# Transformer block with two SwiGLU layers, attention, convolution, gated embedding, normalisation

A Trainium2 kernel in Tile, and a series of changes to it. Each change is traced through the code, then its result is given.

The kernel streams fp32 weights through six "raw" slots and splits each tile into a high and a low float32r part ("whi", "wlo", six slots each). `mm3` forms every product from three PE matmuls into PSUM tags "pa", "pb", "mm" and "tr", two slots each. In the two feed-forward layers `drive` prepares items ahead while at most `HELD = 6` splits are held, and runs them first in, first out. Plain `unit_items` products are interleaved there with `Pair` items, which form two gate blocks by a seven-product scheme. Small follow-up work sits as closures in `queue` and is popped by `pump`; the framework orders data accesses and slot reuse, and `drive` adds a program-order chain per engine.

## The inputs

The reference program's inputs, by name, type and shape:

~~~text
x: float32 [1, 256, 2048]
p: float32 [1, 1, 256, 256]
ffn1_norm: float32 [1, 2048]
ffn1_wg: float32 [1, 2048, 5632]
ffn1_wu: float32 [1, 2048, 5632]
ffn1_wd: float32 [1, 5632, 2048]
mix_norm: float32 [1, 2048]
w_in: float32 [1, 2048, 6144]
rpb: float32 [1, 8, 15, 31]
conv_w: float32 [1, 3, 1024]
conv_b: float32 [1, 1024]
attn_out_norm: float32 [1, 1024]
conv_out_norm: float32 [1, 1024]
w_out: float32 [1, 2048, 2048]
ffn2_norm: float32 [1, 2048]
ffn2_wg: float32 [1, 2048, 5632]
ffn2_wu: float32 [1, 2048, 5632]
ffn2_wd: float32 [1, 5632, 2048]
ple_norm: float32 [1, 2048]
ple_w_gate: float32 [1, 2048, 2048]
ple_w_proj: float32 [1, 256, 2048]
final_norm: float32 [2048]
~~~

## The kernel

This version passes the check below.

~~~python
from collections import deque
from contextlib import ExitStack
from functools import partial
import concourse.bass as bass
import concourse.tile as tile
from concourse import mybir
from concourse.masks import make_identity
from concourse._compat import with_exitstack
F32 = mybir.dt.float32
F32R = mybir.dt.float32r
BF16 = mybir.dt.bfloat16
AF = mybir.ActivationFunctionType
ALU = mybir.AluOpType
AX = mybir.AxisListType
PSUM = bass.MemoryType.PSUM
P = 128
D = 2048
DFF = 5632
KT = D // P
NC = D // 512
SEQ = 256
EPS = 1e-6
SCALE = 128.0 ** -0.5
NWARM = 9
COL = dict(ffn1=0, mix=16, ffn2=32, ple=48, attn=64, conv=72, cb=80, cw=88)
NCOL = 112
@with_exitstack
def block_kernel(ctx, tc, x, xT, pT, cols, fin, bias, mask,
                 wg1, ws1, wu1, wd1, win, wout, wg2, ws2, wu2, wd2, wpg, wpp, out):
    nc = tc.nc
    cpool = ctx.enter_context(tc.tile_pool(name="const", bufs=1))
    wpool = ctx.enter_context(tc.tile_pool(name="weights", bufs=1))
    work = ctx.enter_context(tc.tile_pool(name="work", bufs=2))
    small = ctx.enter_context(tc.tile_pool(name="small", bufs=4))
    psum = ctx.enter_context(tc.tile_pool(name="psum", bufs=2, space=PSUM))
    def act(out, in_, func=AF.Copy, **kw):
        nc.scalar.activation(out=out, in_=in_, func=func, **kw)
    stt = nc.vector.scalar_tensor_tensor
    tt = nc.vector.tensor_tensor
    def f(ap):
        return ap.bitcast(F32)
    col = cpool.tile([P, NCOL], F32, name="col")
    nc.sync.dma_start(out=col, in_=cols)
    ident = cpool.tile([P, P], F32, name="ident")
    make_identity(nc, ident)
    warm = cpool.tile([P, 1], F32, name="warm")
    nc.gpsimd.memset(warm, 1.0)
    act(warm, warm, AF.Silu)
    warm2 = work.tile([P, 512], BF16, tag="junk", name="warm2", bufs=1)
    nc.vector.memset(warm2, 0.0)
    wps = psum.tile([P, 512], F32, tag="tr", name="warm_ps")
    for i in range(NWARM):
        nc.tensor.matmul(wps, lhsT=warm2[:, 0:P], rhs=warm2, start=i == 0, stop=i == NWARM - 1)
    mhalf = cpool.tile([P, 8], F32, name="mhalf")
    nc.gpsimd.memset(mhalf, -0.5)
    h = [cpool.tile([P, D], F32, name=f"h{t}") for t in range(2)]
    aTh = [cpool.tile([P, 4, SEQ], F32R, name=f"aTh{c}") for c in range(4)]
    aTl = [cpool.tile([P, 4, SEQ], F32R, name=f"aTl{c}") for c in range(4)]
    banks = dict(wide=True, unit=0, tr=0)
    def tr_ps(name):
        banks["tr"] += 1
        tag = "pb" if banks["wide"] and banks["tr"] % 2 else "tr"
        return psum.tile([P, 512], F32, tag=tag, name=name)
    def unit_ps(name, wide=True):
        banks["unit"] += 1
        tag = "pa" if wide and banks["unit"] % 2 else "mm"
        return [psum.tile([P, 512], F32, tag=tag, name=f"{name}_{t}") for t in range(2)]
    def big(j, name):
        return (work.tile([P, 4, SEQ], F32R, tag=f"gh{j}", name=name + "h", bufs=1),
                work.tile([P, 4, SEQ], F32R, tag=f"gl{j}", name=name + "l", bufs=1))
    def wk(name):
        return work.tile([P, 512], F32, tag="wk", name=name, bufs=WK)
    WK = 10
    HELD = 6
    def raw_tile(name):
        return wpool.tile([P, 1024], F32, tag="raw", name=f"raw_{name}", bufs=6)
    def fetch(src, name):
        raw = raw_tile(name)
        nc.sync.dma_start(out=raw, in_=src)
        return raw
    def split(raw, name, parts=1):
        hi = wpool.tile([P, 1024], F32R, tag="whi", name=f"whi_{name}", bufs=HELD)
        lo = wpool.tile([P, 1024], F32R, tag="wlo", name=f"wlo_{name}", bufs=HELD)
        n = 1024 // parts
        for i in range(parts):
            sl = slice(i * n, (i + 1) * n)
            act(hi[:, sl], raw[:, sl])
            tt(out=lo[:, sl], in0=raw[:, sl], in1=f(hi[:, sl]), op=ALU.subtract)
        return hi, lo
    def mm3(ps, xh, xl, wh, wl, first, last):
        nc.tensor.matmul(ps, lhsT=xh, rhs=wh, start=first, stop=False)
        nc.tensor.matmul(ps, lhsT=xh, rhs=wl, start=False, stop=False)
        nc.tensor.matmul(ps, lhsT=xl, rhs=wh, start=False, stop=last)
    queue = deque()
    def pump(n=1):
        for _ in range(min(n, len(queue))):
            queue.popleft()()
    def products(ps, x, k, w, kk, last):
        for j in range(2):
            for t in range(2):
                tsl = slice(t * P, (t + 1) * P)
                mm3(ps[t], x[0][:, k + j, tsl], x[1][:, k + j, tsl],
                    w[0][:, j * 512:(j + 1) * 512], w[1][:, j * 512:(j + 1) * 512],
                    kk + j == 0, kk + j == last)
    def unit(w, n, name, lhs, flush_at=None):
        ps = unit_ps(name)
        ng = len(lhs)
        for g in range(ng):
            if g == flush_at:
                pump(len(queue))
            for s in range(2):
                nm = f"{name}_{g}_{s}"
                wt = split(fetch(w[n, g][:, s * 1024:(s + 1) * 1024], nm), nm)
                products(ps, lhs[g], 2 * s, wt, g * 4 + 2 * s, ng * 4 - 1)
                pump()
        return ps
    def unit_items(w, n, name, lhs, done, wide=False, early=None, late=None):
        st = {}
        ng = len(lhs)
        def prep(g, s):
            nm = f"{name}_{g}_{s}"
            src = w[n, g][:, s * 1024:(s + 1) * 1024]
            if early is not None:
                out = early(g, s, nm, src)
            else:
                out = split(fetch(src, nm), nm)
            if late is not None:
                late(g, s)
            return out
        def run(g, s, wt):
            if "ps" not in st:
                banks["wide"] = wide
                st["ps"] = unit_ps(name, wide)
            products(st["ps"], lhs[g], 2 * s, wt, g * 4 + 2 * s, ng * 4 - 1)
            pump()
            if g == ng - 1 and s == 1:
                done(st["ps"])
        for g in range(ng):
            for s in range(2):
                yield 1, partial(prep, g, s), partial(run, g, s)
    def drive(items):
        bb = nc.cur_bb.bb
        first = len(bb.instructions)
        held = 0
        todo = deque()
        def run_one():
            cost, data, run = todo.popleft()
            run(data)
            return cost
        for cost, prep, run in items:
            while held + cost > HELD:
                held -= run_one()
            todo.append((cost, prep() if prep is not None else None, run))
            held += cost
        while todo:
            run_one()
        prev = {}
        for ins in list(bb.instructions)[first:]:
            e = ins.engine
            if e in prev:
                tc.add_manual_dep(ins, prev[e], mybir.DependencyInfo(
                    mybir.DependencyClass.NoSync, mybir.DependencyReason.DATA),
                    reason="program order")
            prev[e] = ins.name
    aT = list(zip(aTh, aTl))
    def split_ps(ps, hi, lo):
        act(hi, ps)
        tt(out=lo, in0=ps, in1=f(hi), op=ALU.subtract)
    stats = {}
    nslot = {}
    def square_stat(which, i, t, o=None, n=512):
        if o is None:
            o = i * 512
        if (which, t) not in stats:
            stats[which, t] = small.tile([P, 5], F32, tag=f"ss{t}", name=f"ss_{which}_{t}", bufs=2)
            nslot[which, t] = 0
        nslot[which, t] += 1
        junk = work.tile([P, 512], F32, tag="junk", name=f"junk_{which}_{i}_{t}", bufs=1)
        act(junk[:, 0:n], h[t][:, o:o + n], AF.Square, accum_out=stats[which, t][:, i:i + 1])
    def rstd_of(which, only=None):
        nm = f"{which}_{only}"
        tsel = (0, 1) if only is None else (only,)
        n = len(tsel)
        s = small.tile([P, n], F32, tag="sm", name=f"sm_{nm}")
        for i, t in enumerate(tsel):
            nc.vector.tensor_reduce(out=s[:, i:i + 1], in_=stats[which, t][:, 0:nslot[which, t]],
                                    op=ALU.add, axis=AX.X)
        s2 = small.tile([P, n], F32, tag="sm2", name=f"sm2_{nm}")
        nc.vector.tensor_scalar(out=s2, in0=s, scalar1=1.0 / D, scalar2=EPS,
                                op0=ALU.mult, op1=ALU.add)
        r = small.tile([P, n], F32, tag="rstd", name=f"rstd_{nm}", bufs=4)
        nc.gpsimd.tensor_tensor(out=r, in0=s2, in1=mhalf[:, 0:n], op=ALU.pow)
        return r
    def next_aT(which, c, p):
        ps = tr_ps(f"trh_{which}_{c}_{p}")
        for kk in range(2):
            k = p * 2 + kk
            for t in range(2):
                nc.tensor.transpose(ps[:, kk * 256 + t * P:kk * 256 + (t + 1) * P],
                                    h[t][:, c * 512 + k * P:c * 512 + (k + 1) * P], ident)
        for kk in range(2):
            k = p * 2 + kk
            g = col[:, COL[which] + c * 4 + k:COL[which] + c * 4 + k + 1]
            act(aTh[c][:, k, :], ps[:, kk * 256:(kk + 1) * 256], scale=g)
            stt(out=aTl[c][:, k, :], in0=ps[:, kk * 256:(kk + 1) * 256], scalar=g,
                in1=f(aTh[c][:, k, :]), op0=ALU.mult, op1=ALU.subtract)
    def finish_chunk(which, c):
        for p in range(2):
            queue.append(partial(next_aT, which, c, p))
        if which == "ffn2" and c < 2:
            for p in range(2):
                queue.append(partial(factors, which, c, p))
        for t in range(2):
            square_stat(which, c, t)
    xraw = {}
    def load_xT(c, k0, n):
        if c not in xraw:
            xraw[c] = work.tile([P, 4, SEQ], F32, tag="y", name=f"xT_{c}", bufs=2)
        raw = xraw[c]
        nc.sync.dma_start(out=raw[:, k0:k0 + n, :],
                          in_=xT[c].rearrange("p (k s) -> p k s", k=4)[:, k0:k0 + n, :])
        for k in range(k0, k0 + n):
            g = col[:, c * 4 + k:c * 4 + k + 1]
            act(aTh[c][:, k, :], raw[:, k, :], scale=g)
            stt(out=aTl[c][:, k, :], in0=raw[:, k, :], scalar=g, in1=f(aTh[c][:, k, :]),
                op0=ALU.mult, op1=ALU.subtract)
    def load_x(g):
        if g in (1, 2):
            t = g - 1
            nc.sync.dma_start(out=h[t], in_=x[t * P:(t + 1) * P, :])
            for c in range(4):
                square_stat("ffn1", c, t)
    def transpose_pair(z, p, name):
        ps = tr_ps(f"{name}_{p}")
        for kk in range(2):
            for t in range(2):
                nc.tensor.transpose(ps[:, kk * 256 + t * P:kk * 256 + (t + 1) * P],
                                    z[t][:, (p * 2 + kk) * P:(p * 2 + kk + 1) * P], ident)
        return ps.rearrange("p (k s) -> p k s", k=2)
    def pair_major(z, p, name, dst):
        hi, lo = dst
        tp = transpose_pair(z, p, name)
        split_ps(tp, hi[:, 2 * p:2 * p + 2, :], lo[:, 2 * p:2 * p + 2, :])
    SF = []
    homes = dict(ffn1=("v", "g2", "g3", "y"), ffn2=("v", "y", "g2", "g3"))
    pairs = dict(v=("vh", "vl"), y=("y", "y"), g2=("gh2", "gl2"), g3=("gh3", "gl3"))
    def factors(nm, c, p, raw=None):
        if c == 0 and p == 0:
            del SF[:]
        if p == 0:
            tags = pairs[homes[nm][c]]
            SF.append([work.tile([P, 4, 2, P], F32R, tag=tags[i], name=f"{nm}s{'hl'[i]}{c}",
                                 bufs=2 if tags[i] == "y" else 1) for i in range(2)])
        sh, sl = SF[c]
        a = wk(f"{nm}sa{c}_{p}")
        k = 2 * p
        if raw is None:
            tt(out=a, in0=f(aTh[c][:, k:k + 2, :].rearrange("p k s -> p (k s)")),
               in1=f(aTl[c][:, k:k + 2, :].rearrange("p k s -> p (k s)")), op=ALU.add)
        else:
            for i in range(2):
                act(a[:, i * SEQ:(i + 1) * SEQ], raw[:, k + i, :],
                    scale=col[:, c * 4 + k + i:c * 4 + k + i + 1])
        a11, a21, a12, a22 = [a[:, i * P:(i + 1) * P] for i in range(4)]
        v = wk(f"{nm}sv{c}_{p}").rearrange("p (i s) -> p i s", i=4)
        tt(out=v[:, 0], in0=a21, in1=a22, op=ALU.subtract)
        tt(out=v[:, 2], in0=a21, in1=a11, op=ALU.subtract)
        tt(out=v[:, 1], in0=a22, in1=v[:, 2], op=ALU.subtract)
        tt(out=v[:, 3], in0=a12, in1=v[:, 1], op=ALU.subtract)
        act(sh[:, :, p], v)
        tt(out=sl[:, :, p], in0=v, in1=f(sh[:, :, p]), op=ALU.subtract)
    def aux(i, k):
        c, j = k // 2, k % 2
        return SF[c][0][:, i - 1, j, :], SF[c][1][:, i - 1, j, :]
    def quad(r, o, k):
        c, j = k // 2, (k % 2) * 2 + o
        return aTh[c][:, j, r * P:(r + 1) * P], aTl[c][:, j, r * P:(r + 1) * P]
    class Pair:
        def __init__(self, nm, w, i, gate):
            self.nm, self.w, self.i, self.gate = f"{nm}s{i}", w, i, gate
        def mm(self, q, x, w, k):
            xh, xl = x
            mm3(self.q[q], xh, xl, w[0], w[1], k == 0, k == 7)
        def prep(self, n):
            nm = f"{self.nm}_{n}"
            w = self.w[self.i]
            if n < 8:
                r = [fetch(w[n, h_], f"{nm}_{h_}") for h_ in range(2)]
                b12, b21, b11, b22 = [r[h_][:, j * 512:(j + 1) * 512]
                                      for h_ in range(2) for j in range(2)]
                tt(out=b12, in0=b12, in1=b22, op=ALU.add)
                tt(out=b11, in0=b12, in1=b11, op=ALU.add)
                tt(out=b22, in0=b11, in1=b21, op=ALU.add)
                return [split(r[h_], f"{nm}_{h_}") for h_ in range(2)]
            k0 = 2 * (n - 8)
            rs = [fetch(w[k0, 1], f"{nm}_0"), fetch(w[k0 + 1, 1], f"{nm}_1")]
            t1 = raw_tile(f"{nm}_t")
            nc.sync.dma_start(out=t1.rearrange("p (k c) -> p k c", k=2),
                              in_=w[k0:k0 + 2, 0, :, 0:512].rearrange("k p c -> p k c"))
            us = [split(rs[d], f"{nm}_{d}") for d in range(2)]
            for d in range(2):
                sl = slice(d * 512, (d + 1) * 512)
                tt(out=t1[:, sl], in0=t1[:, sl], in1=rs[d][:, 0:512], op=ALU.add)
            return us + [split(t1, f"{nm}_t")]
        def run(self, n, us):
            if n in (0, 8):
                self.q = {q: psum.tile([P, 512], F32, tag=tag, name=f"{self.nm}q{q}")
                          for q, tag in (((7, "pa"), (2, "pa"), (6, "pb"), (4, "pb")) if n == 0
                                         else ((1, "pa"), (5, "pa"), (3, "pb")))}
            def col_of(u, j):
                return [z[:, j * 512:(j + 1) * 512] for z in u]
            if n < 8:
                for q, x, h_, j in ((7, aux(3, n), 0, 0), (2, quad(0, 1, n), 0, 1),
                                    (6, aux(2, n), 1, 0), (4, quad(1, 1, n), 1, 1)):
                    self.mm(q, x, col_of(us[h_], j), n)
                if n == 7:
                    self.half()
                return
            k0 = 2 * (n - 8)
            for d in range(2):
                self.mm(1, quad(0, 0, k0 + d), col_of(us[d], 0), k0 + d)
                self.mm(3, aux(4, k0 + d), col_of(us[d], 1), k0 + d)
            for d in range(2):
                self.mm(5, aux(1, k0 + d), col_of(us[2], d), k0 + d)
            if n == 11:
                self.whole()
        def items(self):
            for n in range(12):
                yield 2 if n < 8 else 3, partial(self.prep, n), partial(self.run, n)
        def half(self):
            q = self.q
            self.c = [wk(f"{self.nm}c{i}") for i in range(4)]
            c11, c12, c21, c22 = self.c
            act(c12, q[6])
            act(c11, q[2])
            tt(out=c22, in0=q[7], in1=c12, op=ALU.add)
            tt(out=c21, in0=q[4], in1=c22, op=ALU.subtract)
        def whole(self):
            q = self.q
            c11, c12, c21, c22 = self.c
            x = wk(f"{self.nm}x")
            act(x, q[1])
            tt(out=c11, in0=c11, in1=x, op=ALU.add)
            tt(out=c21, in0=c21, in1=x, op=ALU.add)
            tt(out=x, in0=q[5], in1=x, op=ALU.subtract)
            tt(out=c22, in0=c22, in1=x, op=ALU.add)
            tt(out=c12, in0=c12, in1=x, op=ALU.add)
            tt(out=c12, in0=q[3], in1=c12, op=ALU.add)
            def silu(t):
                for z in self.c[2 * t:2 * t + 2]:
                    act(z, z, AF.Silu, scale=self.gate["rstd"][:, t:t + 1])
            for t in range(2):
                queue.append(partial(silu, t))
    def swiglu(nm, nxt, wg, ws, wu, wd, first):
        gate = {}
        g0 = [wk(f"{nm}sg0_{t}") for t in range(2)]
        def merge(u, pr, sched):
            s_items = pr.items()
            for cnt in sched:
                for _ in range(cnt):
                    yield next(u)
                yield next(s_items)
            assert next(u, None) is None
        def gate0(early=None, late=None):
            def done(ps):
                if first:
                    for t in range(2):
                        act(g0[t], ps[t])
                gate["pg"] = g0 if first else ps
                if not first:
                    silu0()
            return unit_items(wg, 0, f"{nm}g0", aT, done, wide=first, early=early, late=late)
        def silu0():
            gate["rstd"] = rstd_of(nm)
            for t in range(2):
                act(g0[t], gate["pg"][t], AF.Silu, scale=gate["rstd"][:, t:t + 1])
        def up(fc, g, dst, wide=False, late=None):
            def done(pu):
                if first and fc == 0:
                    silu0()
                gs = g()
                for t in range(2):
                    stt(out=gs[t], in0=pu[t], scalar=gate["rstd"][:, t:t + 1], in1=gs[t],
                        op0=ALU.mult, op1=ALU.mult)
                dst.append(big(fc - 1 & 1, f"{nm}g{fc}"))
                for p in range(2):
                    queue.append(partial(pair_major, gs, p, f"{nm}gT{fc}", dst[-1]))
            return unit_items(wu, fc, f"{nm}u{fc}", aT, done, wide=wide, late=late)
        class Lazy:
            def __init__(self, sets, n):
                self.sets, self.n = sets, n
            def __len__(self):
                return self.n
            def __getitem__(self, i):
                return self.sets[i]
        def down(c0, n, sets, last, wide=False):
            for c in range(4):
                def done(po, c=c):
                    for t in range(2):
                        hs = h[t][:, c * 512:(c + 1) * 512]
                        stt(out=hs, in0=po[t], scalar=0.5, in1=hs, op0=ALU.mult, op1=ALU.add)
                    if last:
                        finish_chunk(nxt, c)
                yield from unit_items(wd[:, c0:c0 + n], c, f"{nm}d{c0}_{c}", Lazy(sets, n), done,
                                      wide=wide)
        def nothing(fn=None):
            return 0, None, lambda _: fn() if fn is not None else None
        def opening():
            sets = []
            if first:
                def late(g, s):
                    load_x(g) if s == 0 else None
                    if g == 0:
                        factors(nm, 3, s, xraw[3])
                yield from up(0, lambda: g0, sets, late=late)
            else:
                yield from gate0()
                yield from up(0, lambda: g0, sets)
            yield nothing()
            yield nothing(lambda: pump(len(queue)))
            yield from down(0, 1, sets, False)
        def period(i, pr, wide=False):
            sets = []
            for j in range(2):
                yield from up(1 + 2 * i + j, lambda j=j: [pr.c[j], pr.c[2 + j]], sets, wide)
            yield from down(1 + 2 * i, 2, sets, i == 4, wide)
        def early(g, s, nm_, src):
            raw = raw_tile(nm_)
            m = 1 if g == 0 else 2
            for i in range(0, 2, m):
                load_xT(g, 2 * s + i, m)
                isl = slice(i * 512, (i + m) * 512)
                nc.sync.dma_start(out=raw[:, isl], in_=src[:, isl])
            out = split(raw, nm_, 2)
            if g > 0:
                factors(nm, g - 1, s, xraw[g - 1])
            return out
        def everything():
            if first:
                yield from gate0(early)
                sched = [2, 2, 1, 1, 1, 1, 1, 1, 2, 2, 2, 2]
            else:
                for c in (2, 3):
                    for p in range(2):
                        queue.append(partial(factors, nm, c, p))
                sched = [4, 3, 2, 3, 2, 2, 1, 1, 2, 2, 2, 2]
            pr = Pair(nm, ws, 0, gate)
            yield from merge(opening(), pr, sched)
            for i in range(4):
                nx = Pair(nm, ws, i + 1, gate)
                yield from merge(period(i, pr), nx, [2] * 8 + [4] * 4)
                pr = nx
            yield from period(4, pr, True)
        drive(everything())
        banks["wide"] = True
    swiglu("ffn1", "mix", wg1, ws1, wu1, wd1, True)
    rstd = rstd_of("mix")
    def evict_scaled(ps, name):
        z = []
        for t in range(2):
            zt = wk(f"{name}_{t}")
            act(zt, ps[t], scale=rstd[:, t:t + 1])
            z.append(zt)
        return z
    def group_norm(y, gcol, j, slot, name):
        yn = [None, None]
        def normalise(t):
            ps = tr_ps(f"yt_{name}_{t}")
            ss = small.tile([P, 4], F32, tag="gs", name=f"gs_{name}_{t}")
            for g in range(4):
                gsl = slice(g * P, (g + 1) * P)
                nc.tensor.transpose(ps[:, gsl], y[:, g, t * P:(t + 1) * P], ident)
            junk = work.tile([P, 512], F32, tag="junk", name=f"gj_{name}_{t}", bufs=1)
            for g in range(4):
                gsl = slice(g * P, (g + 1) * P)
                act(junk[:, gsl], ps[:, gsl], AF.Square, accum_out=ss[:, g:g + 1])
            s2 = small.tile([P, 4], F32, tag="gs2", name=f"gs2_{name}_{t}")
            nc.vector.tensor_scalar(out=s2, in0=ss, scalar1=1.0 / 128, scalar2=EPS,
                                    op0=ALU.mult, op1=ALU.add)
            r = small.tile([P, 4], F32, tag="gr", name=f"gr_{name}_{t}")
            nc.gpsimd.tensor_tensor(out=r, in0=s2, in1=mhalf[:, 0:4], op=ALU.pow)
            yn[t] = wk(f"yn_{name}_{t}")
            tt(out=yn[t].rearrange("p (g c) -> p g c", g=4),
               in0=ps.rearrange("p (g c) -> p g c", g=4),
               in1=r.unsqueeze(2).broadcast_to([P, 4, P]), op=ALU.mult)
        def gained(p):
            if p == 0:
                mixed[slot] = big(j, f"m_{name}")
            mh, ml = mixed[slot]
            tp = transpose_pair(yn, p, f"yn_{name}")
            for i in range(2):
                k = p * 2 + i
                g = col[:, gcol + k:gcol + k + 1]
                act(mh[:, k, :], tp[:, i, :], scale=g)
                stt(out=ml[:, k, :], in0=tp[:, i, :], scalar=g, in1=f(mh[:, k, :]),
                    op0=ALU.mult, op1=ALU.subtract)
        def both():
            normalise(0)
            normalise(1)
        return [both, lambda: None, partial(gained, 0), partial(gained, 1)]
    msk = cpool.tile([P, 64], F32, name="msk")
    nc.sync.dma_start(out=msk, in_=mask)
    mixed = [None] * 4
    def head_major(z, j, name, dst):
        def step(p):
            if p == 0:
                dst.append(big(j, name))
            pair_major(z, p, f"{name}T", dst[0])
        queue.append(partial(step, 0))
        queue.append(partial(step, 1))
    def attention(c):
        qd, kd = [], []
        head_major(evict_scaled(unit(win, c, f"q{c}", aT), f"q{c}"), 2, f"q{c}", qd)
        head_major(evict_scaled(unit(win, 2 + c, f"k{c}", aT), f"k{c}"), 3, f"k{c}", kd)
        prob = {}
        ots = {}
        phl = {}
        y = work.tile([P, 4, SEQ], F32, tag="y", name=f"ya{c}", bufs=2)
        def scores(pr, t):
            nm = f"{c}_{pr}_{t}"
            (qh, ql), (kh, kl) = qd[0], kd[0]
            bm = work.tile([P, 512], F32, tag="bm", name=f"bm_{nm}", bufs=2)
            nc.sync.dma_start(out=bm, in_=bias[t, c * 2 + pr])
            nc.gpsimd.tensor_tensor(out=bm.rearrange("p (a b) -> p a b", b=64),
                                    in0=bm.rearrange("p (a b) -> p a b", b=64),
                                    in1=msk.unsqueeze(1).broadcast_to([P, 8, 64]),
                                    op=ALU.add)
            ps = tr_ps(f"s_{nm}")
            for i in range(2):
                hd = pr * 2 + i
                tsl = slice(t * P, (t + 1) * P)
                mm3(ps[:, i * 256:(i + 1) * 256], qh[:, hd, tsl], ql[:, hd, tsl],
                    kh[:, hd, :], kl[:, hd, :], True, True)
            s = wk(f"sc_{nm}")
            stt(out=s, in0=ps, scalar=SCALE, in1=bm, op0=ALU.mult, op1=ALU.add)
            mx = small.tile([P, 2], F32, tag="mx", name=f"mx_{nm}")
            nc.vector.tensor_reduce(out=mx, in_=s.rearrange("p (a b) -> p a b", a=2),
                                    op=ALU.max, axis=AX.X, negate=True)
            z = small.tile([P, 2], F32, tag="z", name=f"z_{nm}")
            for i in range(2):
                act(s[:, i * 256:(i + 1) * 256], s[:, i * 256:(i + 1) * 256], AF.Exp,
                    bias=mx[:, i:i + 1], accum_out=z[:, i:i + 1])
            rz = small.tile([P, 2], F32, tag="rz", name=f"rz_{nm}")
            nc.vector.reciprocal(out=rz, in_=z)
            for i in range(2):
                nc.vector.tensor_scalar_mul(s[:, i * 256:(i + 1) * 256],
                                            s[:, i * 256:(i + 1) * 256], rz[:, i:i + 1])
            prob[pr, t] = s
        def probT(hd):
            pr, i = hd // 2, hd % 2
            ps = tr_ps(f"pT_{c}_{hd}")
            for kt in range(2):
                for t in range(2):
                    nc.tensor.transpose(ps[:, kt * 256 + t * P:kt * 256 + (t + 1) * P],
                                        prob[pr, t][:, i * 256 + kt * P:i * 256 + (kt + 1) * P],
                                        ident)
            ph = work.tile([P, 512], F32R, tag="ph", name=f"ph_{c}_{hd}", bufs=2)
            pl = work.tile([P, 512], F32R, tag="pl", name=f"pl_{c}_{hd}", bufs=2)
            split_ps(ps, ph, pl)
            phl[hd] = ph, pl
        def attend(hd):
            pr, i = hd // 2, hd % 2
            if i == 0:
                ots[pr] = tr_ps(f"ot_{c}_{pr}")
            ot = ots[pr]
            ph, pl = phl[hd]
            for kt in range(2):
                ksl = slice(kt * 256, (kt + 1) * 256)
                hsl = slice(hd * P, (hd + 1) * P)
                mm3(ot[:, i * 256:(i + 1) * 256], vh[:, kt, hsl], vl[:, kt, hsl],
                    ph[:, ksl], pl[:, ksl], kt == 0, kt == 1)
            if i == 1:
                act(y[:, 2 * pr:2 * pr + 2, :], ot.rearrange("p (k s) -> p k s", k=2))
        queue.extend(partial(scores, pr, t) for pr in range(2) for t in range(2))
        pv = unit(win, 4 + c, f"v{c}", aT)
        vh = work.tile([P, 2, 512], F32R, tag="vh", name=f"vh{c}", bufs=1)
        vl = work.tile([P, 2, 512], F32R, tag="vl", name=f"vl{c}", bufs=1)
        for t in range(2):
            act(vh[:, t, :], pv[t], scale=rstd[:, t:t + 1])
            stt(out=vl[:, t, :], in0=pv[t], scalar=rstd[:, t:t + 1], in1=f(vh[:, t, :]),
                op0=ALU.mult, op1=ALU.subtract)
        queue.append(partial(probT, 0))
        for hd in range(3):
            queue.append(partial(probT, hd + 1))
            queue.append(partial(attend, hd))
        queue.append(partial(attend, 3))
        queue.extend(group_norm(y, COL["attn"] + c * 4, c, c, f"a{c}"))
    def conv(c):
        zc = evict_scaled(unit(win, 8 + c, f"c{c}", aT), f"c{c}")
        pu = unit(win, 10 + c, f"u{c}", aT)
        for t in range(2):
            stt(out=zc[t], in0=pu[t], scalar=rstd[:, t:t + 1], in1=zc[t],
                op0=ALU.mult, op1=ALU.mult)
        y = work.tile([P, 4, SEQ], F32, tag="y", name=f"yc{c}", bufs=2)
        def w(j, g):
            o = COL["cw"] + j * 8 + c * 4 + g
            return col[:, o:o + 1]
        def taps(p):
            tp = transpose_pair(zc, p, f"cu{c}")
            for i in range(2):
                g = p * 2 + i
                act(y[:, g, :], tp[:, i, :], AF.Identity, scale=w(1, g),
                    bias=col[:, COL["cb"] + c * 4 + g:COL["cb"] + c * 4 + g + 1])
                stt(out=y[:, g, 1:], in0=tp[:, i, 0:SEQ - 1], scalar=w(0, g), in1=y[:, g, 1:],
                    op0=ALU.mult, op1=ALU.add)
                stt(out=y[:, g, 0:SEQ - 1], in0=tp[:, i, 1:], scalar=w(2, g),
                    in1=y[:, g, 0:SEQ - 1], op0=ALU.mult, op1=ALU.add)
        def gate(p):
            tp = transpose_pair(zb, p, f"zb{c}")
            tt(out=y[:, 2 * p:2 * p + 2, :], in0=tp, in1=y[:, 2 * p:2 * p + 2, :], op=ALU.mult)
        queue.extend(partial(taps, p) for p in range(2))
        zb = evict_scaled(unit(win, 6 + c, f"b{c}", aT), f"b{c}")
        queue.append(lambda: (gate(0), gate(1)))
        queue.extend(group_norm(y, COL["conv"] + c * 4, 2 + c, 2 + c, f"c{c}"))
    attention(0)
    attention(1)
    conv(0)
    conv(1)
    for c in range(4):
        po = unit(wout, c, f"o{c}", mixed, flush_at=3 if c == 0 else 4)
        for t in range(2):
            hs = h[t][:, c * 512:(c + 1) * 512]
            tt(out=hs, in0=po[t], in1=hs, op=ALU.add)
        finish_chunk("ffn2", c)
    swiglu("ffn2", "ple", wg2, ws2, wu2, wd2, False)
    rstd = rstd_of("ple")
    praw = wk("praw").rearrange("p (k s) -> p k s", k=2)
    nc.sync.dma_start(out=praw, in_=pT.rearrange("p (k s) -> p k s", k=2))
    pTh = work.tile([P, 512], F32R, tag="ph", name="pTh", bufs=2).rearrange("p (k s) -> p k s", k=2)
    pTl = work.tile([P, 512], F32R, tag="pl", name="pTl", bufs=2).rearrange("p (k s) -> p k s", k=2)
    act(pTh, praw)
    tt(out=pTl, in0=praw, in1=f(pTh), op=ALU.subtract)
    gfin = [work.tile([P, 1024], F32, tag=f"gl{i}", name=f"gfin{i}", bufs=1) for i in range(2)]
    for i in range(2):
        nc.sync.dma_start(out=gfin[i], in_=fin[i].broadcast_to([P, 1024]))
    hgt = [work.tile([P, 1024], F32, tag=f"gh{i}", name=f"hg{i}", bufs=1) for i in range(4)]
    hg = [[hgt[t * 2 + c // 2][:, (c % 2) * 512:(c % 2 + 1) * 512] for c in range(4)]
          for t in range(2)]
    def ple_sig(t, i, n, pgate):
        s = wk(f"sig{i}_{t}")[:, 0:n]
        act(s, pgate, AF.Sigmoid, scale=rstd[:, t:t + 1])
        return s
    def ple_add(t, i, o, n, s, proj):
        tt(out=s, in0=s, in1=proj, op=ALU.mult)
        hs = h[t][:, o:o + n]
        tt(out=hs, in0=hs, in1=s, op=ALU.add)
        square_stat("fin", i, t, o, n)
    for c in range(4):
        hi, lo = split(fetch(wpp[c // 2][:, (c % 2) * 1024:(c % 2 + 1) * 1024], f"ppr{c}"), f"pp{c}")
        pp = [tr_ps(f"pp{c}_{t}") for t in range(2)]
        for j in range(2):
            for t in range(2):
                tsl = slice(t * P, (t + 1) * P)
                mm3(pp[t], pTh[:, j, tsl], pTl[:, j, tsl], hi[:, j * 512:(j + 1) * 512],
                    lo[:, j * 512:(j + 1) * 512], j == 0, j == 1)
        pr = []
        for t in range(2):
            w_ = wk(f"prj{c}_{t}")
            act(w_, pp[t])
            pr.append(w_)
        if c < 3:
            pg = unit(wpg, c, f"pg{c}", aT)
            for t in range(2):
                ple_add(t, c, c * 512, 512, ple_sig(t, c, 512, pg[t]), pr[t])
                nc.gpsimd.tensor_tensor(out=hg[t][c], in0=h[t][:, c * 512:(c + 1) * 512],
                                        in1=gfin[c // 2][:, (c % 2) * 512:(c % 2 + 1) * 512],
                                        op=ALU.mult)
    pg = unit_ps("pg3")
    pgb = tr_ps("pg3_b")
    late = []
    for g in range(4):
        xh, xl = aT[g]
        for s in range(2):
            hi, lo = split(fetch(wpg[3, g][:, s * 1024:(s + 1) * 1024], f"pg3r_{g}_{s}"),
                           f"pg3_{g}_{s}")
            for j in range(2):
                k = s * 2 + j
                ops = (xh[:, k], xl[:, k], hi[:, j * 512:(j + 1) * 512],
                       lo[:, j * 512:(j + 1) * 512], g * 4 + k)
                late.append(ops)
        if g == 1:
            for t in range(2):
                for a, b, c_, d, kk in late:
                    tsl = slice(t * P, (t + 1) * P)
                    if t == 0:
                        mm3(pg[0], a[:, tsl], b[:, tsl], c_, d, kk == 0, False)
                    else:
                        mm3(pg[1][:, 0:256], a[:, tsl], b[:, tsl], c_[:, 0:256], d[:, 0:256],
                            kk == 0, False)
                        mm3(pgb[:, 0:256], a[:, tsl], b[:, tsl], c_[:, 256:], d[:, 256:],
                            kk == 0, False)
            late = []
    for a, b, c_, d, kk in late:
        mm3(pg[0], a[:, 0:P], b[:, 0:P], c_, d, False, kk == 15)
    for o, dst in ((0, pg[1]), (256, pgb)):
        for a, b, c_, d, kk in late:
            mm3(dst[:, 0:256], a[:, P:], b[:, P:], c_[:, o:o + 256], d[:, o:o + 256],
                False, kk == 15)
    def finish(t):
        r = rstd_of("fin", t)
        for c in range(3):
            if c == 1:
                nc.vector.tensor_scalar_mul(hg[t][c], hg[t][c], r)
            else:
                act(hg[t][c], hg[t][c], scale=r)
            nc.sync.dma_start(out=out[t * P:(t + 1) * P, c * 512:(c + 1) * 512], in_=hg[t][c])
        stt(out=hg[t][3], in0=h[t][:, 1536:], scalar=r, in1=gfin[1][:, 512:],
            op0=ALU.mult, op1=ALU.mult)
        nc.sync.dma_start(out=out[t * P:(t + 1) * P, 1536:], in_=hg[t][3])
    ple_add(0, 3, 1536, 512, ple_sig(0, 3, 512, pg[0]), pr[0])
    sa = ple_sig(1, 3, 256, pg[1][:, 0:256])
    sb = ple_sig(1, 4, 256, pgb[:, 0:256])
    ple_add(1, 3, 1536, 256, sa, pr[1][:, 0:256])
    ple_add(1, 4, 1792, 256, sb, pr[1][:, 256:])
    finish(0)
    finish(1)
def kernel(x, p, ffn1_norm, ffn1_wg, ffn1_wu, ffn1_wd, mix_norm, w_in, rpb, conv_w, conv_b,
           attn_out_norm, conv_out_norm, w_out, ffn2_norm, ffn2_wg, ffn2_wu, ffn2_wd,
           ple_norm, ple_w_gate, ple_w_proj, final_norm):
    import numpy as np
    import concourse.bacc as bacc
    from concourse.bass_utils import run_bass_kernel_spmd
    def tiles(w):
        w = np.asarray(w)[0]
        k, n = w.shape
        return np.ascontiguousarray(
            w.reshape(k // 512, 4, P, n // 512, 512).transpose(3, 0, 2, 1, 4)
        ).reshape(n // 512, k // 512, P, 2048)
    def quads(w):
        w = np.asarray(w)[0][:, 512:]
        return np.ascontiguousarray(
            w.reshape(8, 2, P, 5, 2, 512)[:, (0, 1, 0, 1), :, :, (1, 0, 0, 1)]
            .reshape(2, 2, 8, P, 5, 512).transpose(4, 2, 0, 3, 1, 5)).reshape(5, 8, 2, P, 1024)
    def kmajor(a):
        a = np.asarray(a)
        c = a.shape[1] // 512
        return np.ascontiguousarray(
            a.T.reshape(c, 4, P, SEQ).transpose(0, 2, 1, 3)).reshape(c, P, 4 * SEQ)
    def colv(v):
        return np.asarray(v).reshape(-1, P).T
    x2 = np.asarray(x)[0]
    p2 = np.asarray(p)[0, 0]
    cols = np.ascontiguousarray(np.concatenate(
        [colv(ffn1_norm[0]), colv(mix_norm[0]), colv(ffn2_norm[0]), colv(ple_norm[0]),
         colv(attn_out_norm[0]), colv(conv_out_norm[0]), colv(conv_b[0]),
         colv(conv_w[0][0]), colv(conv_w[0][1]), colv(conv_w[0][2])], axis=1))
    s = np.arange(SEQ)
    row, cc = s // 64, s % 64
    rr = row[None, :] - row[:, None] + 7
    rc = np.clip(cc[None, :] - cc[:, None], -15, 15) + 15
    tab = np.asarray(rpb)[0][:, rr, rc]
    tab = np.ascontiguousarray(
        tab.reshape(4, 2, 2, P, SEQ).transpose(2, 0, 3, 1, 4)).reshape(2, 4, P, 512)
    c64 = np.arange(64)
    st = np.clip(c64 - 8, 0, 48)
    inwin = (c64[None, :] >= st[:, None]) & (c64[None, :] < st[:, None] + 16)
    msk = np.where(inwin, np.float32(0.0), np.float32(-1e30)).astype(np.float32)
    msk = np.ascontiguousarray(np.concatenate([msk, msk], axis=0))
    pw = np.ascontiguousarray(
        np.asarray(ple_w_proj)[0].reshape(2, P, 2, 2, 512).transpose(2, 1, 3, 0, 4)
    ).reshape(2, P, 2048)
    arrays = {
        "x": np.ascontiguousarray(x2),
        "xT": kmajor(x2),
        "pT": np.ascontiguousarray(p2.T.reshape(2, P, SEQ).transpose(1, 0, 2)).reshape(P, 512),
        "cols": cols,
        "fin": np.ascontiguousarray(np.asarray(final_norm).reshape(2, 1, 1024)),
        "bias": tab,
        "mask": msk,
        "wg1": tiles(ffn1_wg[:, :, :512]), "ws1": quads(ffn1_wg), "wu1": tiles(ffn1_wu), "wd1": tiles(ffn1_wd),
        "win": tiles(w_in), "wout": tiles(w_out),
        "wg2": tiles(ffn2_wg[:, :, :512]), "ws2": quads(ffn2_wg), "wu2": tiles(ffn2_wu), "wd2": tiles(ffn2_wd),
        "wpg": tiles(ple_w_gate), "wpp": pw,
    }
    nc = bacc.Bacc("TRN2", target_bir_lowering=False, num_devices=1)
    args = [nc.dram_tensor(f"in_{n}", a.shape, mybir.dt.from_np(a.dtype),
                           kind="ExternalInput").ap() for n, a in arrays.items()]
    args.append(nc.dram_tensor("out_0", (SEQ, D), F32, kind="ExternalOutput").ap())
    with tile.TileContext(nc) as tc:
        block_kernel(tc, *args)
    r = run_bass_kernel_spmd(nc, [{f"in_{n}": a for n, a in arrays.items()}], core_ids=[0])
    return r.results[0]["out_0"].reshape(1, SEQ, D)
~~~

## The check

Each version is built for the chip and then run in the instruction-level simulator with its race detector on. The run must end, and the outputs must be finite and agree with the reference within bounds. A version can fail by a data race (a PSUM bank conflict among them), a semaphore race, a deadlock, NaN or inf, wrong values, a read of memory that it has not written, or a refusal by the build. The simulator fills memory that was never written with NaN and refuses most reads of bytes that still belong to an earlier tile. Tile gives a tile its slot at its first write; tiles of one tag take their slots in the order in which the code first writes them, while other ready work may be reordered; a deadlock over slots is found when the kernel is built.

## Change 1, to the kernel above

~~~diff
--- before.py
+++ after.py
@@ -132,9 +132,9 @@
                 banks["wide"] = wide
                 st["ps"] = unit_ps(name, wide)
             products(st["ps"], lhs[g], 2 * s, wt, g * 4 + 2 * s, ng * 4 - 1)
-            pump()
             if g == ng - 1 and s == 1:
                 done(st["ps"])
+            pump()
         for g in range(ng):
             for s in range(2):
                 yield 1, partial(prep, g, s), partial(run, g, s)
@@ -157,6 +157,7 @@
         prev = {}
         for ins in list(bb.instructions)[first:]:
             e = ins.engine
+            if not str(e).endswith('SP'): continue
             if e in prev:
                 tc.add_manual_dep(ins, prev[e], mybir.DependencyInfo(
                     mybir.DependencyClass.NoSync, mybir.DependencyReason.DATA),
@@ -363,10 +364,7 @@
             assert next(u, None) is None
         def gate0(early=None, late=None):
             def done(ps):
-                if first:
-                    for t in range(2):
-                        act(g0[t], ps[t])
-                gate["pg"] = g0 if first else ps
+                gate["pg"] = ps
                 if not first:
                     silu0()
             return unit_items(wg, 0, f"{nm}g0", aT, done, wide=first, early=early, late=late)
~~~

The change moves `pump()` after `done()` in `unit_items`, limits the manual order in `drive` to SP instructions, and leaves ffn1's first gate in PSUM instead of copying it to `g0`. Two things are to be checked: whether the "pa" tiles in `gate["pg"]` can be released by `silu0` before `Pair.run` must write `q[7]` and `q[2]`, and whether closures popped right after `done()` read only finished tiles.

`unit_ps` puts ffn1's first gate in both "pa" slots. `sched` starts with 2, so the first `Pair.run`, which writes `q[7]` and `q[2]`, is traced before `silu0`, called in the `done` of `up(0)`'s eighth run. `silu0` needs the gate tiles, two "wk" slots for `g0`, and `rstd` from `square_stat`. In "wk" only the 16 tiles of `factors` precede `g0`. The second `h[t]` load follows the fetch of `up(0)` group 2 in SP's chain; that "raw" slot comes from a `split` whose "whi" slots are freed by gate and group 0 matmuls, not by a Pair. No edge holds `silu0`'s acts behind ACT work that waits for "whi". Both acts run, and both "pa" slots pass to `q[7]` and `q[2]`.

`done` in `up` traces `stt(out=gs[t], ...)` before it queues `pair_major`, so the popped transposes depend on finished writes. `banks["wide"]` is False there in all but the last period, which has no `Pair` item, so beside a `Pair` they use "tr" and leave "pb" to `q[6]` and `q[4]`. `finish_chunk` likewise follows the `stt` into `hs`. Seven pumps still precede each `up`'s `done`, against two `silu` closures.

Verdict: it passes the check.

Result: the version passed the check.

## Change 2, on top of change 1

~~~diff
--- before.py
+++ after.py
@@ -157,7 +157,7 @@
         prev = {}
         for ins in list(bb.instructions)[first:]:
             e = ins.engine
-            if not str(e).endswith('SP'): continue
+            if str(e).endswith('SP'): continue
             if e in prev:
                 tc.add_manual_dep(ins, prev[e], mybir.DependencyInfo(
                     mybir.DependencyClass.NoSync, mybir.DependencyReason.DATA),
~~~

The change inverts the engine test in `drive`, so manual program order now binds every engine except SP. Two things are to be checked: whether SP's loads, free to move, still find "raw" and "y" slots in an order that can complete, and whether the "pa" tiles in `gate["pg"]` are released without waiting on PE matmuls chained behind `Pair.run`'s first "pa" writes.

First writes of one tag keep the code's order, so the six "raw" slots and the two "y" slots are granted in the order of the loads, whatever SP's order. A "raw" tile leaves after its `split`. The loads by themselves close no circle.

ffn1's gate fills 2 of 2 "pa" slots, and only `silu0`'s acts read it. When `drive` runs the first `Pair` item, six splits are held: two of that item, two of `up(0)` group 1, two of the second `Pair` item. That run's first matmul writes `q[7]` and waits for "pa". Every matmul that reads the six splits is this one or stands behind it in PE's chain, so 0 of 6 "whi" slots come free. The next prep, `up(0)` group 2, waits at `act(hi[:, sl], raw[:, sl])`.

`silu0` is called in `up(0)`'s eighth run, so ACT's chain keeps its acts behind that waiting `act`. The gate tiles are never released, and the circle is closed. The fetch for that waiting `act` and the next five then fill "raw", and the fetch of group 3 stops as well.

Verdict: it deadlocks.

Result: the version deadlocked.

~~~text
DeadlockException: Deadlock detected!
Tile bm_0_1_0_6458 (needed by I-6459, InstDMACopy from kernel.py::521) is waiting for a slot of tag 'bm' of pool 'work' (bufs=2); all of that tag's slots are held by bm_0_0_0_6380, bm_0_0_1_6419.
Tile ffn1s0q7_494 (needed by I-498, InstMatmult from kernel.py::91) is waiting for a slot of tag 'pa' of pool 'psum' (bufs=2); all of that tag's slots are held by ffn1g0_0_235, ffn1g0_1_236.
Tile whi_ffn1u0_2_0_512 (needed by I-514, InstActivation from kernel.py::37) is waiting for a slot of tag 'whi' of pool 'weights' (bufs=6); all of that tag's slots are held by whi_ffn1s0_0_0_399, whi_ffn1s0_0_1_403, whi_ffn1s0_1_0_486, whi_ffn1s0_1_1_490, whi_ffn1u0_1_0_421, whi_ffn1u0_1_1_449.
[cut]
~~~

## Change 3, to the kernel above

~~~diff
--- before.py
+++ after.py
@@ -132,9 +132,9 @@
                 banks["wide"] = wide
                 st["ps"] = unit_ps(name, wide)
             products(st["ps"], lhs[g], 2 * s, wt, g * 4 + 2 * s, ng * 4 - 1)
-            pump()
             if g == ng - 1 and s == 1:
                 done(st["ps"])
+            pump()
         for g in range(ng):
             for s in range(2):
                 yield 1, partial(prep, g, s), partial(run, g, s)
@@ -157,6 +157,7 @@
         prev = {}
         for ins in list(bb.instructions)[first:]:
             e = ins.engine
+            if not str(e).endswith('SP'): continue
             if e in prev:
                 tc.add_manual_dep(ins, prev[e], mybir.DependencyInfo(
                     mybir.DependencyClass.NoSync, mybir.DependencyReason.DATA),
~~~

The change moves `pump()` after `done()` in `unit_items` and limits the manual program order in `drive` to SP instructions. Two things are to be checked: whether a closure that `done()` has just queued, such as `pair_major`, finds its inputs written and its slots obtainable when popped at once, and whether PE, ACT, DVE and Pool work without the chain can always obtain "whi", "wk" and PSUM slots.

`done` in `up` traces both `stt(out=gs[t], ...)` and appends the `big` tiles before it queues `pair_major`. Popped at once, the transposes depend on written `gs`. The targets use "gh0" and "gh1" in turn (`fc - 1 & 1`); the previous tile of the same tag, if any, was last read by a `down` or a `wout` unit whose matmuls are all traced earlier. The `tr_ps` tile is emptied by `split_ps` in the same closure. Inputs and slots are both there.

Data dependencies remain without the chain, and first writes of one tag keep code order, so no later tile takes an earlier tile's slot. In code order `drive` holds at most six splits for six "whi" slots. In "wk" the peak inside `drive` is six of ten: two gate tiles awaiting transposes and the four tiles of `half`. `act(g0[t], ps[t])` empties both "pa" slots before the first `Pair.run` is traced, and `half` reads all four `q` tiles before `q[1]`, `q[5]` and `q[3]` are written. One unit at a time uses "mm". For these tags a waiting first write therefore depends only on earlier-traced work, which can proceed.

Verdict: it passes the check.

Result: the version passed the check.
